# A change to a kernel

A Trainium2 kernel in raw Bass. Each change is traced through the code before it is run; then its result is given, and at the end why.

## The inputs

From the reference program:

~~~python
D_MODEL = 1024
BATCH = 1
SEQ = 128
DEPTH = 1
DEC_BATCH = 1
DEC_SEQ = 512
PAST_LEN = 128
GRID_W = 64
SSD_EXPAND = 2
SSD_D_INNER = SSD_EXPAND * D_MODEL
SSD_HEADDIM = 64
SSD_HEADS = SSD_D_INNER // SSD_HEADDIM
SSD_GROUPS = 8
D_STATE = 128
CONV_W = 5
CHUNK = 128
XBC_DIM = SSD_D_INNER + 2 * SSD_GROUPS * D_STATE
N_HEADS = 16
N_KV_HEADS = 4
HEAD_DIM = D_MODEL // N_HEADS
Q_BLOCK = 128
ROPE_THETA = 10000.0
N_KEYS = 128
N_EXPERTS = N_KEYS * N_KEYS
PEER_HEADS = 8
PEER_TOPK = 16
PEER_DQ = 256
TOK_BLOCK = 128
EPS = 1e-6
IN_SIZES = (SSD_D_INNER, XBC_DIM, SSD_HEADS, SSD_HEADS, N_HEADS * HEAD_DIM,
            N_KV_HEADS * HEAD_DIM, N_KV_HEADS * HEAD_DIM, D_MODEL, D_MODEL)
IN_DIM = SSD_D_INNER + XBC_DIM + 2 * SSD_HEADS + N_HEADS * HEAD_DIM + 2 * N_KV_HEADS * HEAD_DIM + 2 * D_MODEL
kernel_name = "hybrid_ssd_gqa_peer_diffusion_step"
~~~

The reference program's inputs, by name, type and shape:

~~~text
x_prompt: float32 [1, 128, 1024]
x_sample: float32 [1, 512, 1024]
cache_k: float32 [1, 1, 128, 4, 64]
cache_v: float32 [1, 1, 128, 4, 64]
state_ssm_fwd: float32 [1, 1, 32, 64, 128]
state_ssm_bwd: float32 [1, 1, 32, 64, 128]
c: float32 [1, 1024]
c_ctx: float32 [1024]
w_ada: float32 [1, 1024, 6144]
b_ada: float32 [1, 6144]
norm1_w: float32 [1, 1024]
norm2_w: float32 [1, 1024]
w_in: float32 [1, 1024, 9792]
conv_w: float32 [1, 5, 4096]
conv_b: float32 [1, 4096]
a_log_f: float32 [1, 32]
a_log_b: float32 [1, 32]
dt_bias_f: float32 [1, 32]
dt_bias_b: float32 [1, 32]
d_skip: float32 [1, 32]
ssd_norm_w: float32 [1, 2048]
w_ssd_out: float32 [1, 2048, 1024]
q_norm_w: float32 [1, 64]
k_norm_w: float32 [1, 64]
w_attn_out: float32 [1, 1024, 1024]
w_o: float32 [1, 1024, 1024]
w_pq: float32 [1, 1024, 2048]
peer_keys: float32 [1, 8, 2, 128, 128]
peer_u: float32 [1, 16384, 1024]
peer_v: float32 [1, 16384, 1024]
final_norm_w: float32 [1024]
~~~

## The kernel

This version passes the check below. Parts that the changes do not touch are left out, as marked.

~~~python
from contextlib import ExitStack
import concourse.bass as bass
from concourse import mybir
F32 = mybir.dt.float32
F32R = mybir.dt.float32r
U32 = mybir.dt.uint32
BF16 = mybir.dt.bfloat16
ALU = mybir.AluOpType
ACT = mybir.ActivationFunctionType
AX = mybir.AxisListType
P = 128
D = 1024
KD = D // P
T = 640
NT = T // P
TH = T // 2
EPS = 1e-6
UC = 256
HEADS, HP, NS, GROUPS = 32, 64, 128, 8
HPG = HEADS // GROUPS
DI = HEADS * HP
NH, NKV, HD = 16, 4, 64
# ... lines 23 to 27 left out
TD = T - TS
# ... lines 29 to 31 left out
PAD = CW // 2
WC = P + PAD + 4 * P
# ... lines 34 to 36 left out
N_ZG = 16
# ... lines 38 to 50 left out
U_ZG = U_AT + N_AT
U_SO = U_ZG + N_ZG
# ... lines 53 to 60 left out
class Stream:
    def __init__(self, nc, K):
        self.nc, self.K = nc, K
    def load(self, sp, n, slot):
        K = self.K
# ... lines 66 to 69 left out
    def hi(self, act, n, slot, tensor_through=True):
        K = self.K
        act.wait_ge(K.w_loaded[slot], (n - slot + 2) * 8)
        if tensor_through:
            act.wait_ge(K.hilo_free, n + 1)
        self.nc.scalar.activation(K.whi[slot][:, :], K.raw[slot][:, :], ACT.Copy).then_inc(K.w_hi_done, 1)
    def lo(self, dve, n, slot):
        K = self.K
        dve.wait_ge(K.w_hi_done, n + 1)
        self.nc.vector.tensor_tensor(K.wlo[slot][:, :], K.raw[slot][:, :], K.whi[slot][:, :].bitcast(F32),
                                     ALU.subtract).then_inc(K.w_lo_done, 1)
    def ready(self, pe, n):
        pe.wait_ge(self.K.w_lo_done, n + 1)
def mm3(nc, out, lhs, rhs, first, last):
    (lh, ll), (rh, rl) = lhs, rhs
    nc.tensor.matmul(out, lh, rh, start=first, stop=False)
    nc.tensor.matmul(out, lh, rl, start=False, stop=False)
    return nc.tensor.matmul(out, ll, rh, start=False, stop=last)
def phase_modulate(nc, K, ctx):
    S = Stream(nc, K)
    sem = K.phase_semaphores(ctx)
    sb = lambda n, s, d=F32: ctx.enter_context(nc.sbuf_tensor(n, s, d))
# ... lines 92 to 98 left out
    ssq = sb("ssq", [P, NT])
# ... lines 100 to 115 left out
    sq_done = sem("m_sq"); ms_done = sem("m_ms"); rt_done = sem("m_rt"); rstd_done = sem("m_rstd")
    xn_done = sem("m_xn"); xT_done = sem("m_xT"); xT_ev = sem("m_xT_ev"); dt_mm = sem("m_dt_mm"); dt_ev = sem("m_dt_ev"); hf_done = sem("m_hf"); hhi_done = sem("m_hhi"); hlo_done = sem("m_hlo")
    dtw_in = sem("m_dtw_in"); dtw_hi = sem("m_dtw_hi"); dtw_lo = sem("m_dtw_lo")
    row_done = sem("m_row_done"); col_done = sem("m_col"); modc_done = sem("m_modc"); scale_done = sem("m_scale")
# ... lines 120 to 223 left out
    K.x_turned, K.ada_taken, K.steps_split, K.steps_moved, K.lows_done = xT_done, ada_used, dtw_lo, dt_ev, hlo_done
    K.steps_mm, K.masks_made = dt_mm, iota_done
    @block.tensor
    def _(pe):
# ... lines 228 to 260 left out
        wh, wl = (x[0][:, :].rearrange("p (k c) -> p k c", k=KD) for x in (K.whi, K.wlo))
# ... lines 262 to 273 left out
def phase_tokens(nc, K, ctx):
    S = Stream(nc, K)
    sem = K.phase_semaphores(ctx)
    sb = lambda n, s, d=F32: ctx.enter_context(nc.sbuf_tensor(n, s, d))
    PAIRS = N_TOK // 2
    QH, KH = 8, NKV
    PARTS = (3, 4, 2, 5)
    ps, ps_row = K.bank[0:NT], K.bank[NT]
# ... lines 282 to 295 left out
    ss = [sb(f"q_ss{i}", [P, QH]) for i in range(2)]
# ... lines 297 to 308 left out
    bc = lambda ap: ap.partition_broadcast(P).rearrange("p o h -> p (o h)")
# ... lines 310 to 454 left out
    def _(dve):
# ... lines 456 to 462 left out
        def normed(i, t):
# ... lines 464 to 496 left out
            for f, (j, op) in enumerate(((0, ALU.subtract), (1, ALU.add))):
                link(nc.vector.tensor_tensor(t1[:, 0:n], a, tab(0, j), ALU.mult))
                link(nc.vector.tensor_tensor(t2[:, 0:n], b, tab(1, 1 - j), ALU.mult))
                last = nc.vector.tensor_tensor(qo[:, :, :, f, :], t1[:, 0:n], t2[:, 0:n], op)
# ... lines 501 to 562 left out
    def _(pe):
        K.enter(pe)
        def rows(b):
            for j in range(4):
                pe.wait_ge(ada_in[j], 16 * (b + 1))
            for kd in range(KD):
                for j in range(4):
                    nc.tensor.matmul(ps_row[32 * j:32 * j + 2, b % 2 * UC:(b % 2 + 1) * UC], K.silu_c[:, kd, :],
                                     ada[j][:, kd * UC:(kd + 1) * UC], start=(kd == 0), stop=(kd == KD - 1))
            pe.drain().then_inc(ada_used, 1)
# ... lines 573 to 589 left out
        def first_piece():
# ... lines 591 to 593 left out
            wh, wl = (x[0][:, :].rearrange("p (k c) -> p k c", k=KD)[:, :, 0:P] for x in (K.whi, K.wlo))
# ... lines 595 to 598 left out
        def unit(u):
            i, s = u // 2, u % 2
            S.ready(pe, u)
            wh, wl = (x[s][:, :].rearrange("p (k c) -> p k c", k=KD) for x in (K.whi, K.wlo))
# ... lines 603 to 646 left out
def phase_attention(nc, K, ctx):
    S = Stream(nc, K)
    sem = K.phase_semaphores(ctx)
    sb = lambda n, s, d=F32: ctx.enter_context(nc.sbuf_tensor(n, s, d))
    SCALE = float(HD) ** -0.5
    STEPS = [(hp, qt) for hp in range(NH // 2) for qt in range(1, NT)]
# ... lines 653 to 702 left out
    def _(pe):
        def qk(j):
# ... lines 705 to 707 left out
            def score(e, at, n, q_tile, key):
                rows = slice(64 * e, 64 * e + 64)
# ... lines 710 to 730 left out
        def pv(i):
            hp, half = PARTS[i]
            kv = slice((hp // 2) * HD, (hp // 2 + 1) * HD)
            rows = [slice(64 * e, 64 * e + 64) for e in range(2)]
# ... lines 735 to 743 left out
        def piece(p):
# ... lines 745 to 750 left out
            wh, wl = (x[u % 2][:, :].rearrange("p (k c) -> p k c", k=KD) for x in (K.whi, K.wlo))
# ... lines 752 to 838 left out
        K.last_output = lambda dve: output(len(PARTS) - 1)
        K.last_convolution = last_convolution
# ... lines 841 to 891 left out
        K.last_silu = lambda act: silu(GROUPS - 1)
        K.leave(act)
    K.last_store, K.xc_out = (lambda sp: store_xc(sp, GROUPS - 1)), xc_out
    K.all_sums, K.outputs_copied = pv_done, oev
def phase_attn_out(nc, K, ctx):
    S = Stream(nc, K)
    sem = K.phase_semaphores(ctx)
    sb = lambda n, s, d=F32: ctx.enter_context(nc.sbuf_tensor(n, s, d))
    oT = [sb(f"g_oT{i}", [P, KD, T], F32R) for i in range(2)]
    yb = [sb(f"g_yb{i}", [P, 4, TH]) for i in range(2)]
    ps = [[ctx.enter_context(nc.psum_tensor(f"g_ps{s}{i}", [P, TH], F32)) for i in range(4)] for s in range(2)]
    oh_done = sem("g_oh"); ol_done = sem("g_ol"); mm_done = sem("g_mm"); ev_done = sem("g_ev")
    out_done = [sem("g_out0"), sem("g_out1")]
# ... lines 905 to 923 left out
    def _(pe):
        K.enter(pe)
        for i in range(N_AT):
# ... lines 927 to 930 left out
            wh, wl = (x[s][:, :].rearrange("p (k c) -> p k c", k=KD) for x in (K.whi, K.wlo))
# ... lines 932 to 976 left out
    K.yb_evicted, K.yb_out = ev_done, out_done
def phase_ssd(nc, K, ctx):
    S = Stream(nc, K)
    sem = K.phase_semaphores(ctx)
    sb = lambda n, s, d=F32: ctx.enter_context(nc.sbuf_tensor(n, s, d))
    pb = lambda n, s: ctx.enter_context(nc.psum_tensor(n, s, F32))
    XW = HPG * HP
    STEPS = GROUPS * NT
# ... lines 985 to 995 stand in the diff
    gtr, ltr = sb("s_gtr", [P, P], F32R), sb("s_ltr", [P, P], F32R)
    rTb_done = sem("s_rTb_done"); dA_hi, dA_lo, masks_r = sem("s_dA_hi"), sem("s_dA_lo"), sem("s_masks_r")
    stl = sb("s_stl", [P, P]); stu = sb("s_stu", [P, P])
    A = sb("s_A", [P, HPG, P]); B = sb("s_B", [P, HPG, P])
# ... lines 1000 to 1008 stand in the diff
    tr_mm, xb_done, xs_done, st_mm, st_done = sem("s_tr"), sem("s_xb_done"), sem("s_xs_done"), sem("s_stmm"), sem("s_st_done")
    pv_in = [sem("s_pv_in0"), sem("s_pv_in1")]
    pv_done, pv_step, s_out = sem("s_pv_done"), sem("s_pv_step"), sem("s_s_out")
    rT_done, T_mm, sc_mm, E_done, ml_done = sem("s_rT_done"), sem("s_T"), sem("s_sc"), sem("s_E_done"), sem("s_ml")
    A_done, B_done, PM, M_done = sem("s_A_done"), sem("s_B_done"), sem("s_PM"), sem("s_M_done")
# ... lines 1014 to 1019 stand in the diff
        return ap.unsqueeze(len(ap.shape)).to_broadcast(list(ap.shape) + [n])
    def decay(row, c, g):
        return K.decay[:, row, 4 * g + c * HEADS:4 * g + c * HEADS + HPG]
# ... lines 1023 to 1028 left out
    def pieces_of(q):
        return PIECES[pieces_by(q - 1):pieces_by(q)]
# ... lines 1031 to 1034 left out
    def ssd_steps(q):
        a = q if q < STEPS else None
        b = q - NT if NT <= q < NT + STEPS else None
        f = q - NT - 1 if NT + 1 <= q < NT + 1 + STEPS else None
        return a, b, f
    block = K.block
# ... lines 1041 to 1046 stand in the diff
                sp.wait_ge(tr_mm, NT * (g - 1))
            sp.dma_start(xx[g % 2][:, :, :].rearrange("p m t -> p (m t)"), K.xc_dram[g, :, 0:2 * WC]).then_inc(xx_in[g % 2], 16)
            if g >= 3:
                sp.wait_ge(y_mm, NT * (g - 2))
            sp.dma_start(bc[g % 3][:, :, :].rearrange("p m t -> p (m t)"), K.xc_dram[g, :, 2 * WC:4 * WC]).then_inc(bc_in[g % 3], 16)
        def load_states(g):
            if g >= 2:
                sp.wait_ge(y_mm, NT * (g - 1))
            sp.dma_start(pv[g % 2][:, 0, 0, :], K.state_f[:, 4 * g:4 * g + HPG, :].rearrange("p h d -> p (h d)")).then_inc(pv_in[g % 2], 16)
            sp.dma_start(pv[g % 2][:, 3, 1, :], K.state_b[:, 4 * g:4 * g + HPG, :].rearrange("p h d -> p (h d)")).then_inc(pv_in[g % 2], 16)
        def store_states(g):
            sp.wait_ge(st_done, NT * g + NT)
            sp.dma_start(K.out_new_sf[:, 4 * g:4 * g + HPG, :], heads(st[:, 0, 0, :])).then_inc(s_out, 16)
            sp.dma_start(K.out_new_sb[:, 4 * g:4 * g + HPG, :], heads(st[:, 0, 1, :])).then_inc(s_out, 16)
        def store_y(f):
            g, c = f // NT, f % NT
            sp.wait_ge(gz_done, f + 1)
            if g:
                sp.wait_ge(y_out[c], 16 * g)
            sp.dma_start(K.y_dram[c * P:(c + 1) * P, g * XW:(g + 1) * XW], zst[g % 2][:, c, :]).then_inc(y_out[c], 16)
        def store_piece(u, i):
            if u % 2 and i % 2:
                m = u // 2 * 2 + i // 2
                sp.wait_ge(g_copied, m + 1)
                sp.dma_start(K.gate_dram[m], gst[m % 2][:, :, :].rearrange("p a t -> p (a t)")).then_inc(g_out[m % 2], 16)
        load_group(0)
        load_states(0)
        load_group(1)
# ... lines 1075 to 1081 stand in the diff
                load_states(q // NT)
            if q % NT == 1 and 1 <= q // NT <= GROUPS:
                store_states(q // NT - 1)
            if q >= 1:
                for u, i in pieces_of(q - 1):
                    store_piece(u, i)
                f = ssd_steps(q - 1)[2]
                if f is not None:
                    store_y(f)
# ... lines 1091 to 1101 stand in the diff
        K.enter(pool)
        pool.wait_ge(par_in, 16)
# ... lines 1104 to 1113 left out
        def carry(g, n):
# ... lines 1115 to 1118 left out
            pool.wait_ge(st_done, NT * g + (ORDER.index(c) + 1))
            if n:
                pool.wait_ge(pv_done, 6 * g + n)
# ... lines 1122 to 1125 left out
            nc.gpsimd.tensor_tensor(v[:, to - 1, d, :], v[:, to - 1, d, :], st[:, c, d, :], ALU.add).then_inc(pv_done, 1)
# ... lines 1127 to 1157 left out
    def _(pe):
# ... lines 1159 to 1194 left out
        def outputs(f):
            g, c = f // NT, f % NT
            if f:
                pe.wait_ge(y_done, f)
            if c:
                if 4 * g + c > 1:
                    pe.wait_ge(t3_done, 4 * g + (c - 1))
                pe.wait_ge(pv_done, 6 * g + (c + 2))
                nc.tensor.matmul(ps_so[:, :, :], bc[g % 3][:, 1, c0(c):c0(c) + P], pv[g % 2][:, c - 1], start=True, stop=True)
            pe.wait_ge(M_done, f + 1)
            for h in range(HPG):
                mm = nc.tensor.matmul(ps_y[:, h * HP:(h + 1) * HP], M[f % 2][:, h, :], xb[g % 2][:, c, h * HP:(h + 1) * HP],
                                      start=True, stop=True)
            mm.then_inc(y_mm, 1)
        def piece(u, i):
# ... lines 1210 to 1212 left out
            wh, wl = (x[s][:, :].rearrange("p (k c) -> p k c", k=KD) for x in (K.whi, K.wlo))
            if s == 0:
                n, tc = u // 2 * NT + i, slice(i * P, (i + 1) * P)
# ... lines 1216 to 1222 stand in the diff
                m, half = i // 2, i % 2
                n = u // 2 * 2 + m
                if half == 0 and n:
                    pe.wait_ge(g_copied, n)
                cols = slice(m * P, (m + 1) * P)
                for k in range(4 * half, 4 * half + 4):
                    for lhs, rhs, first, last in ((wh, K.hT[0], k == 0, False), (wh, K.hT[1], False, False),
                                                  (wl, K.hT[0], False, k == KD - 1)):
                        for h in range(2):
                            mm = nc.tensor.matmul(ps_g[:, h, 0:TH], lhs[:, k, cols], rhs[:, k, h * TH:(h + 1) * TH],
# ... lines 1233 to 1239 stand in the diff
                between(b)
            if q == 0:
                pe.wait_ge(K.yb_evicted, 4 * (N_AT - 1))
            for u, i in todo[:split_point(todo)]:
# ... lines 1244 to 1246 left out
            if 1 <= q <= STEPS:
                states(q - 1)
            if f is not None:
                outputs(f)
            if a is not None:
# ... lines 1252 to 1257 stand in the diff
        K.enter(act)
        nc.scalar.activation(dAh[:, :, :], K.dtA[:, :, :], ACT.Copy).then_inc(dA_hi, 1)
        nc.scalar.activation(gtr[:, :], K.tri_gt[:, :], ACT.Copy).then_inc(masks_r, 1)
        nc.scalar.activation(ltr[:, :], K.tri_lt[:, :], ACT.Copy).then_inc(masks_r, 1)
        act.wait_ge(dA_lo, 1)
        def token_major(a):
            g, c = a // NT, ORDER[a % NT]
            act.wait_ge(tr_mm, a + 1)
            if a % NT == 0 and g >= 2:
                act.wait_ge(y_mm, NT * (g - 1))
                act.wait_ge(xd_done, NT * (g - 1))
            nc.scalar.activation(xb[g % 2][:, c, :], ps_tr, ACT.Copy).then_inc(xb_done, 1)
        def chunk_states(a):
            g, k = a // NT, a % NT
            act.wait_ge(st_mm, a + 1)
            if g and k == 0:
                act.wait_ge(pv_done, 6 * g - 5)
            if g and k == 1:
                act.wait_ge(pv_done, 6 * g)
            if g and k == 4:
                act.wait_ge(s_out, 32 * g)
            nc.scalar.activation(st[:, ORDER[k]], ps_st[:, :, :], ACT.Copy).then_inc(st_done, 1)
# ... lines 1280 to 1286 left out
        def exps(b):
            act.wait_ge(T_mm, b + 1)
            if b >= 2:
                act.wait_ge(y_mm, b - 1)
            nc.scalar.activation(M[b % 2][:, :, :], ps_T[:, :, :], ACT.Exp).then_inc(E_done, 1)
        def evacuate(u, i):
            if u % 2 == 0:
                n = u // 2 * NT + i
                act.wait_ge(z_mm, n + 1)
                z = zst[u // 2 % 2]
                if u >= 4:
# ... lines 1298 to 1304 stand in the diff
                    nc.scalar.activation(z[:, :, :], z[:, :, :], ACT.Silu).then_inc(z_silu, 1)
            elif i % 2:
                n = u // 2 * 2 + i // 2
                act.wait_ge(g_mm, n + 1)
                if n >= 2:
                    act.wait_ge(g_out[n % 2], 16 * (n // 2))
                nc.scalar.activation(gst[n % 2][:, :, :], ps_g[:, :, 0:TH], ACT.Copy).then_inc(g_copied, 1)
                if i == 3:
                    act.sem_inc(K.hilo_free, 1)
        def squares(f):
            g, c = f // NT, f % NT
            act.wait_ge(gz_done, f + 1)
# ... lines 1317 to 1325 stand in the diff
                    backward_rT(b + 1)
            for u, i in todo[:split_point(todo)]:
                evacuate(u, i)
            if ssd_steps(q - 1)[2] is not None:
                squares(ssd_steps(q - 1)[2])
# ... lines 1331 to 1333 left out
                token_major(a)
            for u, i in todo[split_point(todo):]:
# ... lines 1336 to 1341 stand in the diff
        K.enter(dve)
        dve.wait_ge(dA_hi, 1)
# ... lines 1344 to 1353 left out
        def masks(b):
# ... lines 1355 to 1358 left out
            nc.vector.tensor_tensor(stu[:, :], ps_sc, K.tri_ge[:, :], ALU.mult).then_inc(ml_done, 1)
        def mix(b):
            g, c = b // NT, b % NT
            dve.wait_ge(ml_done, b + 1)
            at = 4 * g + HEADS
            nc.vector.tensor_tensor(B[:, :, :], stu[:, :].unsqueeze(1).to_broadcast([P, HPG, P]),
                                    per_head(K.dt[:, c, at:at + HPG], P), ALU.mult).then_inc(B_done, 1)
# ... lines 1366 to 1371 left out
        def finish(f):
            g, c = f // NT, f % NT
            dve.wait_ge(y_mm, f + 1)
            dve.wait_ge(xd_done, f + 1)
            if f:
                dve.wait_ge(gz_done, f)
            y = xd[f % 2]
            if c:
                at = 4 * g + c * HEADS
                nc.vector.tensor_tensor(t3[:, :, :].rearrange("p a (h d) -> p a h d", h=HPG),
                                        ps_so[:, :, :].rearrange("p a (h d) -> p a h d", h=HPG),
                                        per_head(K.decay[:, 0:4:3, at:at + HPG], HP), ALU.mult).then_inc(t3_done, 1)
                nc.vector.tensor_tensor(y[:, :], ps_y[:, 0:XW], xd[f % 2][:, :], ALU.add).then_inc(y_step, 1)
                dve.wait_ge(t3_done, 4 * g + c)
                dve.wait_ge(y_step, 8 * g + (2 * c - 1))
                nc.vector.tensor_tensor(y[:, :], y[:, :], t3[:, 0, :], ALU.add).then_inc(y_step, 1)
                dve.wait_ge(y_step, 8 * g + 2 * c)
                nc.vector.tensor_tensor(y[:, :], y[:, :], t3[:, 1, :], ALU.add).then_inc(y_done, 1)
            else:
                nc.vector.tensor_tensor(y[:, :], ps_y[:, 0:XW], xd[f % 2][:, :], ALU.add).then_inc(y_done, 1)
# ... lines 1392 to 1398 stand in the diff
            if b is not None:
                masks(b)
            if f is not None:
                finish(f)
            if a is not None:
                weighted(a)
            if b is not None:
# ... lines 1406 to 1412 stand in the diff
    sb = lambda n, s, d=F32: ctx.enter_context(nc.sbuf_tensor(n, s, d))
    GW = HPG * HP
    NK = DI // P
    with ExitStack() as gate_ctx:
        ga0 = gate_ctx.enter_context(nc.sbuf_tensor("o_ga0", [P, 2, T], F32))
    K.merged_hi_last = sb("o_mhl", [P, 2, T], F32R)
# ... lines 1419 to 1433 stand in the diff
    mm_done = sem("o_mm"); sig_done = sem("o_sig"); scaled = sem("o_scaled"); other = sem("o_other"); added = sem("o_added")
    def merged_high_of(c):
        return K.merged_hi[:, 2 * c:2 * c + 2, :] if c < 3 else K.merged_hi_last[:, :, :]
# ... lines 1437 to 1442 left out
    block = K.block
    @block.sync
# ... lines 1445 to 1464 stand in the diff
        for c in range(4):
            if c:
                S.load(sp, U_SO + 2 * c + 3, 1)
            S.load(sp, U_SO + 2 * c + 4, 0)
# ... lines 1469 to 1473 left out
    def _(pe):
        K.enter(pe)
        pe.sem_inc(K.so_free, 8)
        def token_factors():
            pe.wait_ge(diag_done, NT)
            for t in range(NT):
# ... lines 1480 to 1486 stand in the diff
            g = k // 2
# ... lines 1488 to 1495 stand in the diff
                    mm = nc.tensor.transpose(tr_bank(k, b)[:, at:at + P], y[g % 3][:, t, (k % 2) * P:(k % 2 + 1) * P], K.ident[:, :])
                mm.then_inc(tr_done, 1)
        def product(kk, s, m, wh, wl):
            k, cols = kk % KD, slice(m * P, (m + 1) * P)
            for lhs, rhs, f, l in ((wh, K.yT[0], kk == 0, False), (wh, K.yT[1], False, False), (wl, K.yT[0], False, kk == NK - 1)):
                for h in range(2):
                    mm = nc.tensor.matmul(ps[s][2 * m + h][:, 0:TH], lhs[:, k, cols], rhs[:, kk, h * TH:(h + 1) * TH], start=f, stop=l)
            return mm
# ... lines 1504 to 1518 stand in the diff
                pe.drain().then_inc(K.hilo_free, 1)
            if kk + 2 < NK:
# ... lines 1521 to 1526 stand in the diff
                    for k in range(KD):
                        mm = product(half * KD + k, c % 2, m, *weights(half))
# ... lines 1529 to 1533 left out
    def _(pool):
        K.enter(pool)
        pool.wait_ge(row_done, 2)
# ... lines 1537 to 1543 left out
    def _(act):
        K.enter(act)
        def high(k):
            for b in range(2):
                act.wait_ge(tr_done, 2 * k + b + 1)
                nc.scalar.activation(K.yT[0][:, k, columns(b)], tr_bank(k, b)[:, 0:width(b)], ACT.Copy, scale=wc[:, k:k + 1]).then_inc(hi_done, 1)
# ... lines 1550 to 1569 stand in the diff
                S.hi(act, 2 * c + (U_SO + 2), 0)
            act.wait_ge(ld[s], 48 * (c // 2) + 48)
            nc.scalar.activation(gb[s][:, :, :], gb[s][:, :, :], ACT.Sigmoid).then_inc(sig_done, 1)
# ... lines 1573 to 1581 left out
    def _(dve):
        K.enter(dve)
        def low(k):
            for b in range(2):
                dve.wait_ge(hi_done, 2 * k + b + 1)
                nc.vector.scalar_tensor_tensor(K.yT[1][:, k, columns(b)], tr_bank(k, b)[:, 0:width(b)], wc[:, k:k + 1],
                                               K.yT[0][:, k, columns(b)].bitcast(F32), ALU.mult, ALU.subtract).then_inc(lo_done, 1)
        def merged_low(c):
# ... lines 1590 to 1603 stand in the diff
            s = c % 2
            if c:
                S.lo(dve, 2 * c + (U_SO + 2), 0)
# ... lines 1607 to 1613 left out
            for b in range(4):
                v = ga[s][:, b // 2, (b % 2) * TH:(b % 2 + 1) * TH]
                nc.vector.tensor_tensor(v, v, ps[s][b][:, 0:TH], ALU.mult).then_inc(K.so_free, 1)
# ... lines 1617 to 1624 left out
    K.all_products, K.merged_split = mm_done, ml
def phase_mix_out(nc, K, ctx):
    S = Stream(nc, K)
    sem = K.phase_semaphores(ctx)
    sb = lambda n, s, d=F32: ctx.enter_context(nc.sbuf_tensor(n, s, d))
    high = lambda k: K.merged_hi[:, k, :] if k < 6 else K.merged_hi_last[:, k - 6, :]
# ... lines 1631 to 1638 left out
    ss = sb("x_ss", [P, NT])
    ps = [ctx.enter_context(nc.psum_tensor(f"x_ps{t}", [P, 2 * UC], F32)) for t in range(NT)]
# ... lines 1641 to 1643 left out
    r_done = sem("x_r"); xn_done = sem("x_xn"); tr_done = sem("x_tr"); hf_done = sem("x_hf_done"); hh = sem("x_hh"); hl = sem("x_hl")
# ... lines 1645 to 1667 left out
    def _(pe):
# ... lines 1669 to 1678 left out
        for n in range(U_O, U_PQ):
            i, s = (n - U_O) // 2, n % 2
            S.ready(pe, n)
            wh, wl = (w[s][:, :].rearrange("p (k c) -> p k c", k=KD) for w in (K.whi, K.wlo))
# ... lines 1683 to 1706 left out
    def _(act):
        K.enter(act)
        def squares(t):
            act.wait_ge(res, NT + t + 1)
            if t >= 2:
                act.wait_ge(tr_done, 2 * (t - 1))
            nc.scalar.activation(xn[t % 2], x[:, t, :], ACT.Square, accum_out=ss[:, t:t + 1]).then_inc(sq_done, 1)
# ... lines 1714 to 1716 left out
        def modulated(t):
            for h in range(2):
                n = half(t, h)
                act.wait_ge(tr_done, n + 1)
                for k in range(4):
                    kd = 4 * h + k
                    nc.scalar.activation(hf(t)[:, kd, :], ps_x[n % 3][:, k, :], ACT.Identity,
                                         scale=K.mul2[:, kd, group(t):group(t) + 1],
# ... lines 1725 to 1782 left out
def phase_route(nc, K, ctx):
    S = Stream(nc, K)
    sem = K.phase_semaphores(ctx)
    sb = lambda n, s, d=F32: ctx.enter_context(nc.sbuf_tensor(n, s, d))
# ... lines 1787 to 1802 left out
    BLOCKS = [(0, 1, 3, 8), (24, 4, 4, 4), (40, 8, 8, 1), (48, 0, 1, 16)]
    ps_S = ctx.enter_context(nc.psum_tensor("r_psS", [P, 2, TS], F32))
    ps_D = [ctx.enter_context(nc.psum_tensor(f"r_psD{m}", [P, TD], F32)) for m in range(2)]
    ps = [ps_S[:, 0, :], ps_D[0][:, :], ps_S[:, 1, :], ps_D[1][:, :]]
# ... lines 1807 to 1819 left out
    tr_done = sem("r_tr"); ev_done = sem("r_ev")
# ... lines 1821 to 1851 left out
    def _(pe):
        K.enter(pe)
        def queries(h, s):
# ... lines 1855 to 1857 left out
            wh, wl = (w[s][:, :].rearrange("p (k c) -> p k c", k=KD) for w in (K.whi, K.wlo))
# ... lines 1859 to 2041 left out
def phase_gates(nc, K, ctx):
    sem = K.phase_semaphores(ctx)
    sb = lambda n, s, d=F32: ctx.enter_context(nc.sbuf_tensor(n, s, d))
    TB, Q, HOT = 64, 8, 3
    STEPS, BLOCKS = TB // Q, TD // TB
# ... lines 2047 to 2053 left out
    ps = [[ctx.enter_context(nc.psum_tensor(f"e_ps{u}{i}", [P, Q // 2, P], F32)) for i in range(2)] for u in range(2)]
# ... lines 2055 to 2058 left out
    K.ae_in = sem("p_ae_in"); K.ve_in = [sem("p_ve_in0"), sem("p_ve_in1")]
    K.gate_products, K.gates_copied, K.rows_copied, K.last_gates = mm_done, ev_done, row_done, stage[(BLOCKS - 1) % 2]
    block = K.block
    @block.sync
    def _(sp):
# ... lines 2064 to 2070 left out
        for b in range(G_PAIRED):
            sp.wait_ge(ev_done, 2 * STEPS * (b + 1))
            rows = K.g_pairs[:, :, b].rearrange("n j i t -> j n (i t)")
# ... lines 2074 to 2099 left out
    def _(pe):
        K.enter(pe)
        def rows(t):
            if t:
                pe.wait_ge(row_done, 2 * t)
            for k in range(KD):
                o = ps_h[k // 4][:, k % 4, :]
                nc.tensor.matmul(o, K.h2S[0][:, k, t * P:(t + 1) * P], identr[:, :], start=True, stop=False)
                mm = nc.tensor.matmul(o, K.h2S[1][:, k, t * P:(t + 1) * P], identr[:, :], start=False, stop=True)
            mm.then_inc(row_mm, 1)
# ... lines 2110 to 2141 left out
def phase_experts(nc, K, ctx):
    sem = K.phase_semaphores(ctx)
    sb = lambda n, s, d=F32: ctx.enter_context(nc.sbuf_tensor(n, s, d))
    TB = 64
# ... lines 2146 to 2151 left out
    OUTS = [(t, d) for t in range(NTD) for d in range(2)]
# ... lines 2153 to 2162 left out
    ss = sb("p_ss", [P, NT])
# ... lines 2164 to 2169 left out
    ps_y = [ctx.enter_context(nc.psum_tensor(f"p_py{i}", [P, 512], F32)) for i in range(len(OUTS))]
# ... lines 2171 to 2177 left out
    y_mm = sem("p_y_mm")
    dot_done = sem("p_dot"); sg_done = sem("p_sg_done"); sw_done = sem("p_sw_done"); v_done = sem("p_v_done"); zeroed = sem("p_zero")
    scaled = sem("p_scaled"); summed = sem("p_summed"); sq_done = sem("p_sq_done"); ms_done = sem("p_ms"); rt_done = sem("p_rt")
    r_done = sem("p_r"); o_done = sem("p_o"); out = sem("p_out")
# ... lines 2182 to 2272 left out
    def _(pe):
        K.enter(pe)
        def hidden(r):
            slot = slot_of(u_unit(r))
            pe.wait_ge(K.w_lo_done, u_unit(r) + 1)
            wh, wl = (x[slot][:, :].rearrange("p (k c) -> p k c", k=KD) for x in (K.whi, K.wlo))
# ... lines 2279 to 2372 left out
    def _(dve):
# ... lines 2374 to 2382 left out
        def gated(n, a):
            dve.wait_ge(g_in[n % 2], 32 * (n // 2 + 1))
            for c in range(2):
                rows = a[:, c, :].rearrange("p (b t) -> p b t", t=TB)
# ... lines 2387 to 2491 left out
def run_phase(nc, K, phase, begins=True, ends=True):
    if begins:
        K.new_ctx, K.new_sems, K.phases_left = ExitStack(), [], K.phases_run
        K.phases_run += 1
    phases_left, sem_ctx, sems = K.phases_left, K.new_ctx, K.new_sems
    def phase_semaphores(ctx):
        def sem(name):
            sems.append(sem_ctx.enter_context(nc.semaphore(name)))
            return sems[-1]
        return sem
    def clear_previous(pool):
        if begins:
            for s in K.previous_sems:
                pool.sem_clear(s)
    def enter(engine):
        if begins and phases_left:
            engine.wait_ge(K.left, 5 * phases_left)
    def leave(engine):
        if ends:
            engine.drain().then_inc(K.left, 1)
    K.phase_semaphores, K.clear_previous, K.enter, K.leave = phase_semaphores, clear_previous, enter, leave
    with ExitStack() as ctx:
        phase(nc, K, ctx)
    if ends:
        K.previous_ctx.close()
        K.previous_ctx, K.previous_sems = K.new_ctx, K.new_sems
def build(nc, K):
    ctx = ExitStack()
    with ctx:
        sb = lambda n, s, d=F32: ctx.enter_context(nc.sbuf_tensor(n, s, d))
        sem = lambda n: ctx.enter_context(nc.semaphore(n))
        K.raw = [sb(f"w_raw{i}", [P, 8 * UC]) for i in range(2)]
        K.whi = [sb(f"w_hi{i}", [P, 8 * UC], F32R) for i in range(2)]
        K.wlo = [sb(f"w_lo{i}", [P, 8 * UC], F32R) for i in range(2)]
        K.w_loaded = [sem("w_loaded0"), sem("w_loaded1")]
        K.previous_ctx, K.previous_sems = ExitStack(), []
        K.left, K.phases_run = sem("phases_left"), 0
        K.block = ctx.enter_context(nc.Block())
        K.w_hi_done, K.w_lo_done, K.hilo_free = (sem(n) for n in ("w_hi_done", "w_lo_done", "hilo_free"))
        K.ident, K.ones, K.iota = sb("ident", [P, P]), sb("ones", [P, P]), sb("iota", [P, P])
        K.tri_le, K.tri_gt, K.tri_ge, K.tri_lt = (sb(n, [P, P]) for n in ("tri_le", "tri_gt", "tri_ge", "tri_lt"))
# ... lines 2533 to 2538 stand in the diff
            K.hT = [h_ctx.enter_context(nc.sbuf_tensor(f"hT{i}", [P, KD, T], F32R)) for i in range(2)]
            with ExitStack() as o:
                K.QT = o.enter_context(nc.sbuf_tensor("QT", [P, KD, T], F32))
                with ExitStack() as kv:
# ... lines 2543 to 2545 left out
                    with ExitStack() as banks:
                        K.bank = [K.pieces[:, 0, :], K.pieces[:, 1, :]]
                        K.bank += [banks.enter_context(nc.psum_tensor(f"t_bank{i}", [P, 2 * UC], F32)) for i in range(2, 8)]
                        run_phase(nc, K, phase_modulate, ends=False)
# ... lines 2550 to 2569 stand in the diff
            K.h2S = [s.enter_context(nc.sbuf_tensor(f"h2S{i}", [P, KD, TS], F32R)) for i in range(2)]
            K.h32 = s.enter_context(nc.sbuf_tensor("h32", [P, KD, TD], F32))
            run_phase(nc, K, phase_mix_out, begins=False)
            K.slotsT = s.enter_context(nc.sbuf_tensor("slotsT", [P, 3, TD], F32))
# ... lines 2574 to 2577 left out
        run_phase(nc, K, phase_experts, begins=False)
# ... lines 2579 to 2582 left out
def kernel(**inputs):
# ... lines 2584 to 2588 left out
    w_in = a["w_in"][0]
    z, xs, bc, cc, dtw, qkv, ga, gb = np.split(w_in, [2048, 4096, 5120, 6144, 6208, 7744, 8768], axis=1)
# ... lines 2591 to 2629 left out
    K = Shared()
# ... lines 2631 to 2638 left out
        setattr(K, name, nc.dram_tensor(name, shape, F32, kind="Internal").ap())
# ... lines 2640 to 2645 left out
~~~

## The check

Each version is built for the chip and then run in the instruction-level simulator with its race detector on. The run must end, and the outputs must be finite and agree with the reference within bounds. A version can fail by a data race, a semaphore race, a deadlock, NaN or inf, wrong values, a read of memory that it has not written, or a refusal by the build. The simulator fills memory that was never written with NaN and refuses most reads of bytes that still belong to an earlier tile.

## Change 1, to the kernel above

~~~diff
--- before.py
+++ after.py
@@ -985,11 +985,9 @@
     ORDER = [4, 3, 2, 1, 0]
     SLOTQ = STEPS + NT + 1
     c0 = lambda c: 0 if c == 0 else P + PAD + (c - 1) * P
-    xx = [sb(f"s_xx{i}", [P, 2, WC]) for i in range(2)]
-    bc = [sb(f"s_bc{i}", [P, 2, WC]) for i in range(3)]
+    zst = [sb(f"s_zst{i}", [P, NT, UC]) for i in range(2)]
     xb = [sb(f"s_xb{i}", [P, NT, XW + NS]) for i in range(2)]
     xs = [sb(f"s_xs{i}", [P, 2, XW]) for i in range(2)]
-    st = sb("s_st", [P, NT, 2, XW])
     pv = [sb(f"s_pv{i}", [P, 4, 2, XW]) for i in range(2)]
     rT = sb("s_rT", [P, 2, 2, HPG, P], F32R)
     dAh = sb("s_dAh", [P, NT, 64], F32R)
@@ -1000,9 +998,15 @@
     M = [sb(f"s_M{i}", [P, HPG, P]) for i in range(2)]
     t3 = sb("s_t3", [P, 2, XW]); xd = [sb(f"s_xd{i}", [P, XW]) for i in range(2)]
     dsk = sb("s_dsk", [P, HEADS])
-    zst = [sb(f"s_zst{i}", [P, NT, UC]) for i in range(2)]; gst = [sb(f"s_gst{i}", [P, 2, TH]) for i in range(2)]
-    ps_z = pb("s_pz", [P, UC]); ps_trs = pb("s_ptr", [P, XW + 2 * NS]); ps_T = pb("s_pT", [P, HPG, P]); ps_so = pb("s_pso", [P, 2, XW])
-    ps_st = pb("s_pst", [P, 2, XW]); ps_y = pb("s_py", [P, XW])
+    st = sb("s_st", [P, NT, 2, XW]); gst = [sb(f"s_gst{i}", [P, 2, TH]) for i in range(2)]
+    bc = [sb(f"s_bc{i}", [P, 2, WC]) for i in range(2)]
+    rows_at = (nc.sbuf_base + 31) // 32 * 32
+    xx = [sb(f"s_xx{i}", [P, 2, WC]) for i in range(2)]
+    bc += [sb("s_bc2", [P, 2, WC])]
+    K.y_rows = [nc.alloc_sbuf_tensor_at(f"o_y{i}", [P, NT, XW], F32, offset=rows_at + i * 4 * NT * XW) for i in range(3)]
+    K.merged_hi = nc.alloc_sbuf_tensor_at("o_mh", [P, 6, T], F32R, offset=rows_at)
+    ps_z = pb("s_pz", [P, 512]); ps_T = pb("s_pT", [P, HPG, P]); ps_so = pb("s_pso", [P, 2, XW]); ps_y = pb("s_py", [P, 512])
+    ps_st = pb("s_pst", [P, 2, XW]); ps_trs = pb("s_ptr", [P, XW + 2 * NS])
     ps_g = pb("s_pg", [P, 2, 512])
     ps_tr, ps_sc = ps_trs[:, 0:XW + NS], ps_trs[:, XW + NS:XW + 2 * NS]
     par_in = sem("s_par"); xx_in = [sem("s_xx_in0"), sem("s_xx_in1")]; bc_in = [sem(f"s_bc_in{i}") for i in range(3)]
@@ -1014,6 +1018,7 @@
     y_mm, xd_done, t3_done, y_step, y_done = sem("s_y"), sem("s_xd_done"), sem("s_t3_done"), sem("s_y_step"), sem("s_y_done")
     y_out = [sem(f"s_y_out{c}") for c in range(NT)]
     z_mm, z_copied, z_silu, gz_done, sq_done = sem("s_zmm"), sem("s_zcp"), sem("s_zsilu"), sem("s_gz"), sem("s_sq_done")
+    K.y_in = [sem(f"o_y_in{i}") for i in range(3)]; K.w_in = sem("o_w_in")
     g_mm, g_copied, g_out = sem("s_gmm"), sem("s_gcp"), [sem("s_gout0"), sem("s_gout1")]
     heads = lambda ap: ap.rearrange("p (h d) -> p h d", d=HP)
     def per_head(ap, n):
@@ -1041,6 +1046,7 @@
     @block.sync
     def _(sp):
         K.enter(sp)
+        sp.dma_start(K.norm_cols[:, :], K.ssd_norm_w).then_inc(K.w_in, 16)
         sp.dma_start(dsk[:, :], K.d_skip.partition_broadcast(P).rearrange("p o h -> p (o h)")).then_inc(par_in, 16)
         def load_group(g):
             if g >= 2:
@@ -1075,7 +1081,16 @@
         for s in range(2):
             sp.wait_ge(K.yb_out[s], 16 * N_AT // 2)
         S.load(sp, U_ZG + 3, 1)
-        for q in range(SLOTQ + 1):
+        def load_rows(g):
+            for c in range(NT):
+                sp.wait_ge(y_out[c], 16 * (g + 1))
+            sp.dma_start(K.y_rows[g % 3][:, :, :], K.y_dram[:, g * XW:(g + 1) * XW].rearrange("(t p) c -> p t c", p=P)).then_inc(K.y_in[g % 3], 16)
+        for q in range(SLOTQ):
+            if q == STEPS + 2:
+                sp.wait_ge(tr_mm, STEPS)
+                sp.wait_ge(y_mm, NT * (GROUPS - 2))
+                for g in range(3):
+                    load_rows(g)
             if q % NT == 0 and 1 <= q // NT and q // NT + 1 < GROUPS:
                 load_group(q // NT + 1)
             if q % NT == 0 and 1 <= q // NT < GROUPS:
@@ -1091,11 +1106,7 @@
                 for u in last_pieces(q - 1):
                     if u + 4 <= N_ZG + 2:
                         S.load(sp, U_ZG + u + 4, u % 2)
-        sp.wait_ge(s_out, GROUPS * 32)
-        for c in range(NT):
-            sp.wait_ge(y_out[c], GROUPS * 16)
-        for s in range(2):
-            sp.wait_ge(g_out[s], GROUPS * 16)
+        K.store_last_y, K.load_y_rows = (lambda sp: store_y(STEPS - 1)), load_rows
         K.leave(sp)
     @block.gpsimd
     def _(pool):
@@ -1216,7 +1227,7 @@
                 if n:
                     pe.wait_ge(z_copied, n)
                 for k in range(KD):
-                    mm = mm3(nc, ps_z[:, :], (K.hT[0][:, k, tc], K.hT[1][:, k, tc]), (wh[:, k, :], wl[:, k, :]),
+                    mm = mm3(nc, ps_z[:, 0:UC], (K.hT[0][:, k, tc], K.hT[1][:, k, tc]), (wh[:, k, :], wl[:, k, :]),
                              k == 0, k == KD - 1)
                 mm.then_inc(z_mm, 1)
             else:
@@ -1233,7 +1244,7 @@
                                                   start=first, stop=last)
                 if half:
                     mm.then_inc(g_mm, 1)
-        for q in range(SLOTQ):
+        for q in range(SLOTQ - 1):
             a, b, f = ssd_steps(q)
             todo = pieces_of(q)
             if b is not None:
@@ -1252,6 +1263,7 @@
                 transposes(a)
             for u, i in todo[split_point(todo):]:
                 piece(u, i)
+        K.last_chunk = lambda pe: outputs(STEPS - 1)
         K.leave(pe)
     @block.scalar
     def _(act):
@@ -1298,7 +1310,7 @@
                     f = n - 2 * NT
                     act.wait_ge(sq_done, f + 1)
                     act.wait_ge(y_out[i], 16 * (f // NT + 1))
-                nc.scalar.activation(z[:, i, :], ps_z[:, :], ACT.Copy).then_inc(z_copied, 1)
+                nc.scalar.activation(z[:, i, :], ps_z[:, 0:UC], ACT.Copy).then_inc(z_copied, 1)
                 if i == NT - 1:
                     act.sem_inc(K.hilo_free, 1)
                     act.wait_ge(z_copied, n + 1)
@@ -1317,9 +1329,9 @@
             nc.scalar.activation(xd[f % 2][:, :], zst[g % 2][:, c, :], ACT.Square, accum_out=K.ssq[:, c, g:g + 1]).then_inc(sq_done, 1)
         backward_rT(0)
         S.hi(act, U_ZG + 1, 1)
-        for q in range(SLOTQ + 1):
+        for q in range(SLOTQ):
             a, b, f = ssd_steps(q)
-            todo = pieces_of(q) if q < SLOTQ else []
+            todo = pieces_of(q)
             if b is not None:
                 exps(b)
                 if b + 1 < STEPS:
@@ -1336,6 +1348,7 @@
                 evacuate(u, i)
             for u in last_pieces(q):
                 S.hi(act, U_ZG + u + 2, u % 2)
+        K.last_squares = lambda act: squares(STEPS - 1)
         K.leave(act)
     @block.vector
     def _(dve):
@@ -1392,7 +1405,7 @@
             dve.wait_ge(y_done, f + 1)
             dve.wait_ge(z_silu, g + 1)
             nc.vector.tensor_tensor(zst[g % 2][:, c, :], y[:, :], zst[g % 2][:, c, :], ALU.mult).then_inc(gz_done, 1)
-        for q in range(SLOTQ + 1):
+        for q in range(SLOTQ - 1):
             a, b, f = ssd_steps(q)
             if q == 1:
                 S.lo(dve, U_ZG + 1, 1)
@@ -1406,7 +1419,10 @@
                 mix(b)
             for u in last_pieces(q - 1):
                 S.lo(dve, U_ZG + u + 2, u % 2)
+        K.last_finish = lambda dve: finish(STEPS - 1)
         K.leave(dve)
+    K.states_out, K.states_carried, K.gates_out, K.squares_done = s_out, pv_done, g_out, sq_done
+    K.states_copied, K.scores_masked, K.y_stepped, K.t3_scaled = st_done, ml_done, y_step, t3_done
 def phase_ssd_out(nc, K, ctx):
     S = Stream(nc, K)
     sem = K.phase_semaphores(ctx)
@@ -1419,15 +1435,13 @@
     ga = [ga0, sb("o_ga1", [P, 2, T])]
     gb = [sb(f"o_gb{i}", [P, 2, T]) for i in range(2)]
     mb = [sb(f"o_mb{i}", [P, 2, T]) for i in range(2)]
-    wc = sb("o_wc", [P, NK]); ss = sb("o_ss", [P, NT]); rrow = sb("o_rrow", [P, T])
-    with ExitStack() as rows_ctx:
-        y = [rows_ctx.enter_context(nc.sbuf_tensor(f"o_y{i}", [P, NT, GW], F32)) for i in range(3)]
-    K.merged_hi = sb("o_mh", [P, 6, T], F32R)
+    wc, y = K.norm_cols, K.y_rows
+    ss = sb("o_ss", [P, NT]); rrow = sb("o_rrow", [P, T])
     ps = [[ctx.enter_context(nc.psum_tensor(f"o_ps{s}{i}", [P, 512], F32)) for i in range(4)] for s in range(2)]
     diag = mb[1][:, 0, :].rearrange("p (t c) -> p t c", t=NT)
     HALF = (slice(0, 3), slice(3, NT))
     ld = [sem("o_ld0"), sem("o_ld1")]
-    y_in = [sem(f"o_y_in{i}") for i in range(3)]; w_in = sem("o_w_in")
+    y_in, w_in = K.y_in, K.w_in
     ss_done = sem("o_ss_done"); ms_done = sem("o_ms"); rt_done = sem("o_rt"); r_done = sem("o_r"); diag_done = sem("o_diag_done")
     row_mm = sem("o_row_mm"); row_done = sem("o_row"); tr_done = sem("o_tr"); hi_done = sem("o_hi"); lo_done = sem("o_lo")
     mh = sem("o_mh_done"); ml = sem("o_ml_done")
@@ -1445,20 +1459,19 @@
     def _(sp):
         K.enter(sp)
         def rows(g):
-            if g >= 3:
-                sp.wait_ge(tr_done, 4 * (g - 2))
-            sp.dma_start(y[g % 3][:, :, :], K.y_dram[:, g * GW:(g + 1) * GW].rearrange("(t p) c -> p t c", p=P)).then_inc(y_in[g % 3], 16)
+            sp.wait_ge(tr_done, 4 * (g - 2))
+            K.load_y_rows(g)
         def block_dmas(c, s):
             sp.dma_start(ga[s][:, :, :], K.gate_dram[2 * c:2 * c + 2].rearrange("m p t -> p m t")).then_inc(ld[s], 16)
             sp.dma_start(gb[s][:, :, :], K.gate_dram[KD + 2 * c:KD + 2 * c + 2].rearrange("m p t -> p m t")).then_inc(ld[s], 16)
             sp.dma_start(mb[s][:, :, :], K.yb_dram[2 * c:2 * c + 2].rearrange("m p t -> p m t")).then_inc(ld[s], 16)
-        rows(0)
-        sp.dma_start(wc[:, :], K.ssd_norm_w).then_inc(w_in, 16)
-        rows(1)
-        rows(2)
+        K.store_last_y(sp)
         S.load(sp, U_SO + 3, 1)
         for g in range(3, GROUPS):
             rows(g)
+        for s in range(2):
+            sp.wait_ge(K.gates_out[s], GROUPS * 16)
+        sp.wait_ge(K.squares_done, GROUPS * NT)
         block_dmas(0, 0)
         sp.wait_ge(row_mm, 1)
         block_dmas(1, 1)
@@ -1480,7 +1493,7 @@
                 for h in range(2):
                     a, b = max(t * P, h * TH), min((t + 1) * P, (h + 1) * TH)
                     if a < b:
-                        mm = nc.tensor.matmul(ps[1][2 + h][:, a - h * TH:b - h * TH], K.ones[:, :], diag[:, t, a - t * P:b - t * P],
+                        mm = nc.tensor.matmul(ps[1][h][:, a - h * TH:b - h * TH], K.ones[:, :], diag[:, t, a - t * P:b - t * P],
                                               start=True, stop=True)
             mm.then_inc(row_mm, 1)
         def transposes(k):
@@ -1488,8 +1501,9 @@
             pe.wait_ge(y_in[g % 3], 16 * (g // 3 + 1))
             if k >= 2:
                 pe.wait_ge(lo_done, 2 * (k - 1))
-            if k == 1:
-                pe.wait_ge(row_done, 2)
+            if k == 0:
+                pe.wait_ge(K.states_copied, GROUPS * NT)
+                pe.wait_ge(K.scores_masked, GROUPS * NT)
             for b in range(2):
                 for t in range(HALF[b].start, HALF[b].stop):
                     at = (t - HALF[b].start) * P
@@ -1504,15 +1518,20 @@
         def weights(half):
             return [x[half][:, :].rearrange("p (k c) -> p k c", k=KD) for x in (K.whi, K.wlo)]
         transposes(0)
-        token_factors()
         transposes(1)
+        K.last_chunk(pe)
         for kk in range(NK):
             half = kk // KD
             if kk % KD == 0:
                 S.ready(pe, U_SO + half)
             pe.wait_ge(lo_done, 2 * kk + 2)
             for m in range(2):
+                if kk == 0 and m == 1:
+                    pe.wait_ge(K.t3_scaled, GROUPS * (NT - 1))
+                    pe.wait_ge(K.y_stepped, 2 * GROUPS * (NT - 1) - 1)
                 mm = product(kk, 0, m, *weights(half))
+            if kk == NK - 2:
+                token_factors()
             if kk == NK - 1:
                 mm.then_inc(mm_done, 1)
             if kk % KD == KD - 1:
@@ -1521,6 +1540,8 @@
                 transposes(kk + 2)
         for c in range(1, 4):
             pe.wait_ge(K.so_free, 4 * c + 4)
+            if c == 1:
+                pe.wait_ge(row_done, 2)
             for half in range(2):
                 S.ready(pe, 2 * c + (U_SO + half))
                 for m in range(2):
@@ -1550,20 +1571,23 @@
         def merged_high(c):
             act.wait_ge(added, c + 1)
             nc.scalar.activation(merged_high_of(c), K.merged[:, 2 * c:2 * c + 2, :], ACT.Copy).then_inc(mh, 1)
-        act.wait_ge(ms_done, 1)
-        nc.scalar.activation(ss[:, :], ss[:, :], ACT.Sqrt).then_inc(rt_done, 1)
-        act.wait_ge(r_done, 1)
-        for t in range(NT):
-            nc.scalar.activation(diag[:, t, :], K.ident[:, :], ACT.Copy, scale=ss[:, t:t + 1]).then_inc(diag_done, 1)
         act.wait_ge(w_in, 16)
-        high(0)
+        for k in range(NK):
+            high(k)
+            if k == 1:
+                K.last_squares(act)
+            if k == 3:
+                act.wait_ge(ms_done, 1)
+                nc.scalar.activation(ss[:, :], ss[:, :], ACT.Sqrt).then_inc(rt_done, 1)
+            if k == 4:
+                act.wait_ge(r_done, 1)
+                for t in range(NT):
+                    nc.scalar.activation(diag[:, t, :], K.ident[:, :], ACT.Copy, scale=ss[:, t:t + 1]).then_inc(diag_done, 1)
+            if k == 12:
+                S.hi(act, U_SO + 2, 0)
         act.wait_ge(row_mm, 1)
         for h in range(2):
-            nc.scalar.activation(rrow[:, h * TH:(h + 1) * TH], ps[1][2 + h][:, 0:TH], ACT.Copy).then_inc(row_done, 1)
-        for k in range(1, NK):
-            high(k)
-            if k == 12:
-                S.hi(act, U_SO + 2, 0)
+            nc.scalar.activation(rrow[:, h * TH:(h + 1) * TH], ps[1][h][:, 0:TH], ACT.Copy).then_inc(row_done, 1)
         for c in range(4):
             s = c % 2
             if c:
@@ -1590,14 +1614,22 @@
             dve.wait_ge(mh, c + 1)
             nc.vector.tensor_tensor(K.merged_lo[:, 2 * c:2 * c + 2, :], K.merged[:, 2 * c:2 * c + 2, :],
                                     merged_high_of(c).bitcast(F32), ALU.subtract).then_inc(ml, 1)
-        nc.vector.tensor_reduce(ss[:, :], K.ssq[:, :, :], axis=AX.X, op=ALU.add).then_inc(ss_done, 1)
-        dve.wait_ge(ss_done, 1)
-        nc.vector.tensor_scalar(ss[:, :], ss[:, :], 1.0 / DI, EPS, ALU.mult, ALU.add).then_inc(ms_done, 1)
-        dve.wait_ge(rt_done, 1)
-        nc.vector.reciprocal(ss[:, :], ss[:, :]).then_inc(r_done, 1)
         dve.wait_ge(w_in, 16)
+        dve.wait_ge(K.states_out, GROUPS * 32)
+        dve.wait_ge(K.states_carried, GROUPS * 6)
         for k in range(NK):
             low(k)
+            if k == 1:
+                K.last_finish(dve)
+                S.lo(dve, U_SO + 1, 1)
+            if k == 2:
+                dve.wait_ge(K.squares_done, GROUPS * NT)
+                nc.vector.tensor_reduce(ss[:, :], K.ssq[:, :, :], axis=AX.X, op=ALU.add).then_inc(ss_done, 1)
+                dve.wait_ge(ss_done, 1)
+                nc.vector.tensor_scalar(ss[:, :], ss[:, :], 1.0 / DI, EPS, ALU.mult, ALU.add).then_inc(ms_done, 1)
+            if k == 3:
+                dve.wait_ge(rt_done, 1)
+                nc.vector.reciprocal(ss[:, :], ss[:, :]).then_inc(r_done, 1)
             if k == 14:
                 S.lo(dve, U_SO + 2, 0)
         for c in range(4):
@@ -2533,6 +2565,7 @@
         K.mul1, K.add1, K.mul2, K.add2 = (sb(n, [P, KD, 2]) for n in ("mul1", "add1", "mul2", "add2"))
         K.silu_c = sb("silu_c", [P, KD, 2])
         K.ssq = sb("ssd_ssq", [P, NT, GROUPS])
+        K.norm_cols = sb("ssd_norm_cols", [P, DI // P])
         K.dt, K.dtA = sb("dt", [P, NT, 64]), sb("dtA", [P, NT, 64])
         K.decay = sb("decay", [P, 6, NT * HEADS])
         with ExitStack() as h_ctx:
@@ -2550,20 +2583,20 @@
                         run_phase(nc, K, phase_tokens, begins=False)
                     run_phase(nc, K, phase_attention, ends=False)
                 run_phase(nc, K, phase_attn_out, begins=False)
-            run_phase(nc, K, phase_ssd)
+            run_phase(nc, K, phase_ssd, ends=False)
         K.so_free = sem("so_free")
         with ExitStack() as m:
             K.merged = m.enter_context(nc.sbuf_tensor("merged", [P, KD, T], F32))
         K.merged_lo = sb("merged_lo", [P, KD, T], F32R)
         with ExitStack() as yc:
             K.yT = [yc.enter_context(nc.sbuf_tensor(f"yT{i}", [P, DI // P, T], F32R)) for i in range(2)]
-            run_phase(nc, K, phase_ssd_out, ends=False)
+            run_phase(nc, K, phase_ssd_out, begins=False, ends=False)
         K.h2D = [sb(f"h2D{i}", [P, KD, TD], F32R) for i in range(2)]
         flat = K.merged[:, :, :].rearrange("p k t -> p (k t)")
         K.hrow, K.ysum = (flat[:, i * NTS * D:(i + 1) * NTS * D].rearrange("p (t d) -> p t d", t=NTS) for i in range(2))
         K.sidx, K.sgate = (flat[:, 4 * D + i * NTS * SLOTS:4 * D + (i + 1) * NTS * SLOTS].bitcast(d).rearrange("p (t s) -> p t s", t=NTS)
                            for i, d in enumerate((U32, F32)))
-        K.g_out = [sem("g_out0"), sem("g_out1")]
+        K.g_out = [sem("gate_rows0"), sem("gate_rows1")]
         K.gathered = [sem(f"gathered{b}") for b in range(RING)]
         with ExitStack() as s:
             v_at = nc.sbuf_base
~~~

### Trace

1. Hunks in order.
- SSD allocation: `zst` moves first; `st`, `gst`, `bc`, `xx` move last. `K.y_rows` and `K.merged_hi` alias `xx` and `bc[2]`. PSUM tensors are reordered.
- `K.y_in`, `K.w_in` are created early, and the norm columns load into `K.norm_cols`.
- sync: `load_rows(0..2)` at q == 42; loop shortened to 46 trips; final waits removed; last store exported.
- PE, ACT, DVE: loops shortened; the last chunk, squares and finish exported.
- Output phase: rows reuse, new waits, token factors moved to kk == 14 and into `ps[1][h]`, the ss chain interleaved.
- Phases: `phase_ssd` has `ends=False` and `phase_ssd_out` has `begins=False`, so the barrier goes. One semaphore pair is renamed.

2. Do the aliases fit? WC = 128+2+512 = 642, so each `xx`/`bc` tensor is 5136 bytes. `y_rows` takes 3*5*256*4 = 15360 bytes, and `merged_hi` 6*640*4 = 15360. `xx` twice plus `bc[2]` is at least 15408. They fit.

3. Is the early row load ordered? STEPS = 40, and `load_rows` at q=42 waits `tr_mm` 40 and `y_mm` 30. `tr_mm` is also what the xx reload trusts. `bc[2]` serves g = 2 and 5, and group 5 ends at f=29, so `y_mm` 30 covers it. Stores issued by then reach f=34, so `y_out[c]` >= 48 is reachable. Each store waits `y_out[c]` at 16*g before adding another 16, so these waits are not ambiguous. This closes.

4. Does every engine still get its trips? f = q-6. PE and DVE end at q=44, f=38, and the exported calls supply f=39. The sync engine at q=45 stores f=38, and `store_last_y` stores 39. ACT's `squares` at q=45 handles 38; `last_squares` handles 39. DVE's `S.lo` for `last_pieces(44)` would run at q=45, which is gone; `S.lo(dve, U_SO + 1, 1)` after low(1) is exactly u=15 (U_ZG+17). That fits the last piece (15,3) standing in trip 44, though `pieces_by` is left out.

5. Is there a cycle? PE: transposes(0), transposes(1), outputs(39). The latter needs `y_done` 39 and `M_done` 40, both from DVE/Pool work before this. ACT high(0), high(1) need `tr_done` 4. DVE low(1) needs `hi_done` 4, then finish(39) needs `y_mm` 40. ACT squares(39) needs `gz_done` 40. PE at kk=0, m=1 waits `t3_scaled` 32 and `y_stepped` 63-8 = 55: 2*8*4-1 = 63 is the actual target. The count corrects to 63: finish makes two `y_step` increments for each of 32 chunks, 64 in all, and the 63rd is the last read of `ps_y`. It is reachable. The ss chain: low(2), `squares_done` 40, ms; ACT after high(3), Sqrt; DVE after low(3), reciprocal; ACT after high(4), diag. No cycle.

6. Which banks meet? Allocation order gives `ps_z` 0, `ps_T` 1, `ps_so` 2, `ps_y` 3, `ps_st` 4, `ps_trs` 5, `ps_g` 6 and 7. The output phase has `ps[0]` on 0-3 and `ps[1]` on 4-7, assuming allocation upwards. Product (0, m=0) writes 0 and 1 after `lo_done` 2, which follows high(0) on ACT, hence ACT's loop. Banks 2 and 3 are held by step 5's waits. transposes(0) waits `states_copied` 40 and `scores_masked` 40, the readers of banks 4 and 5.

7. What protects banks 6 and 7 for transposes(1)? `tr_bank` is left out, but the removed `if k == 1: pe.wait_ge(row_done, 2)`, with token factors then in `ps[1][2 + h]`, indicates odd k uses `ps[1][2]` and `[3]`, i.e. `ps_g`. The last reader is ACT's `activation(gst[n % 2]..., ps_g...)` for n=15, incrementing `g_copied` to 16. PE waits only `g_copied` 15, before n=15's matmuls. transposes(1) waits just `y_in[0]` 16, whose DMA was issued at q=42. `scores_masked` comes from DVE. high(0) follows the copy on ACT, but transposes(1) does not wait for high(0). So PE can write banks 6 and 7 while ACT reads them. The Trainium skill's PSUM page says such bank-and-quadrant overlap raises a collision and must be semaphore-guarded. This is a finding, conditional on the hidden `tr_bank`.

8. What lies under `yT[0]`? Base B holds `hT[0]` and `hT[1]`, 20480 bytes each, up to B+40960. `zst[0]` is first in the SSD phase, at B+40960, and `zst[1]` at B+46080, 5120 bytes. After the close, `merged` and then `merged_lo` take B to B+20480, so `yT[0]` spans B+20480 to B+61440. A k column is 2560 bytes. k 0-7 cover `hT[1]`, whose PE readers precede the transposes in program order. k 8, 9 cover `zst[0]`; k 10, 11 cover `zst[1]`.

9. Are the stores from `zst[1]` finished at high(10)? Group 7 (f = 35..39) lives in `zst[1]`. Its stores raise `y_out[c]` to 128. high(10) waits `tr_done` 21; transposes(10) waits `y_in[2]` 32, the DMA of `load_rows(5)`. That waits `y_out[c]` >= 96 only. Only `load_rows(7)` waits 128, and this gates k=14. `high(10)` and `high(11)` write bytes that the group 7 stores read, for example chunk 4 at offset 4096 of `zst[1]`, inside column 11. Could queue order on sync save it? `store_last_y` is issued before rows(3), and the DMA page of the Trainium skill says that within one queue of one SDMA engine, when a later descriptor completes, an earlier one has finished reading; with 128 partitions outermost, the stores and `load_rows(5)` use the same 16 engines. `gz_done` and `squares_done` concern DVE and ACT, not the DMA. The removed final `y_out` waits of `GROUPS * 16`, plus the barrier, formerly covered this. The suspicion closes through the full `y_in[2]` count that transposes(10) waits for.

10. Does `zst[0]` close? Group 6 stores reach 112, and each group 7 store waits `y_out[c]` 112 before issue; all are issued before rows(3), whose DMA gates k=6. It closes for k 8 and 9.

11. Others. Token factors at kk=14 write banks 4 and 5 after `lo_done` 30, so low(14) has read them. Products for c=1 wait `row_done` 2. DVE's low waits `states_out` 256 and `states_carried` 48 before writing `yT[1]`. Gate stores are awaited through `gates_out` 128 before the reloads. These close.

12. Ranking: the first met is transposes(1) against ACT's last `ps_g` copy. These are unordered accesses. Counts and cycles showed no deadlock. The forecast is a data race.

Verdict before the run: it fails with a data race (chance of passing: 10 in 100).

### Result

The version failed with a data race.

~~~text
PsumBankConflict: PSUM bank conflict (core 0): Activation READ(s_pg) and the earlier PE WRITE(o_ps12) both use PSUM bank 6, partitions 0-31, and nothing orders them: the earlier instruction is PE instruction #5942 and engine Activation is only synchronized with PE instructions through #5929.
Prior Instruction I-12502 :  PE Matmult out=[dt.float32@o_ps12_set+256:[[512, 128], [1, 128]]] in=[dt.float32@ident_set:[[128, 128], [1, 128]], dt.float32@o_y0_6567_set+640:[[1280, 128], [1, 128]]] start_tensor_calc=True stop_tensor_calc=True is_transpose=True tile_size=(128, 128) tile_position=(0, 0)  update:S[o_tr]++1
Current Instruction I-11273 : ACT Activation wait:S[s_gout1]>=112 out=[dt.float32@s_gst1_set:[[640, 128], [1, 640]]] in=[dt.float32@s_pg_set:[[1024, 128], [512, 2], [1, 320]], 0, 1, 0] func=ActivationFunctionType.Copy  update:S[s_gcp]++1
~~~

## Trying a fix

Step 7: PE instruction #5942 is transposes(1) into `o_ps12`, bank 6; ACT's read of `s_pg` is unordered. PE must wait for `g_copied` 16. Mended too: `low(1)`, which overwrites chunk 4 of `xb[1]` before `outputs(39)` reads it; waits for step 9's `zst[1]` stores are added as well.

~~~diff
--- before.py
+++ after.py
@@ -1424,4 +1424,5 @@
     K.states_out, K.states_carried, K.gates_out, K.squares_done = s_out, pv_done, g_out, sq_done
     K.states_copied, K.scores_masked, K.y_stepped, K.t3_scaled = st_done, ml_done, y_step, t3_done
+    K.gate_parts_copied, K.y_stored = g_copied, y_out
 def phase_ssd_out(nc, K, ctx):
     S = Stream(nc, K)
@@ -1505,4 +1506,6 @@
                 pe.wait_ge(K.states_copied, GROUPS * NT)
                 pe.wait_ge(K.scores_masked, GROUPS * NT)
+            if k == 1:
+                pe.wait_ge(K.gate_parts_copied, 2 * GROUPS)
             for b in range(2):
                 for t in range(HALF[b].start, HALF[b].stop):
@@ -1574,4 +1577,7 @@
         act.wait_ge(w_in, 16)
         for k in range(NK):
+            if k == 10:
+                for c in range(NT):
+                    act.wait_ge(K.y_stored[c], GROUPS * 16)
             high(k)
             if k == 1:
@@ -1619,7 +1625,8 @@
         dve.wait_ge(K.states_carried, GROUPS * 6)
         for k in range(NK):
+            if k == 1:
+                K.last_finish(dve)
             low(k)
             if k == 1:
-                K.last_finish(dve)
                 S.lo(dve, U_SO + 1, 1)
             if k == 2:
~~~

Eight gate units give two copies each, so 16 is the last read of `ps_g`. Five `y_out` counts of 128 close `zst[1]` before `high(10)`. `finish(39)` before `low(1)` waits for `y_mm` 40; PE reaches it without any `lo_done`, so no cycle appears. The store of chunk 39 follows `gz_done` 40, independent of `high(10)`. The remaining risk is a reader on left-out lines or another overlap that the first fault hid. Chance of passing: 73 in 100.

The patched version passed the check.

The pass confirms the order of `transposes(1)` after the last gate copy; the patched version was not run on a chip. It cures the fault, and gives up the overlap of `low(1)` with PE's last chunk. The hunks for `high(10)` and `low(1)` were not tested alone. "before `outputs(39)` reads it" is too strong: the two were unordered, so either could come first.

## Why change 1 failed

PE's own `pe.wait_ge(g_copied, n)` stops at 15. Before the change, `leave` drained every engine and `enter` waited on `K.left`; `ends=False` with `begins=False` removed that. The deciding rule comes from the Trainium skill's PSUM page: two engines on one bank and quadrant need ordering. A chip does not arbitrate. If the two overlap there, it raises `PSUM_COLLISION` and readers mostly get wrong data.

The trace in hindsight. Step 7 decided it: it inferred odd k's banks from a removed wait because `tr_bank` is left out, and the run bore it out. Step 8 holds by the printed layout.

Step 11 is false: "DVE's low waits `states_out` 256 and `states_carried` 48 before writing `yT[1]`. ... These close." Those waits cover state stores and carries, not PE's read in `outputs(39)`. By the printed sizes `xb[1]` starts at B+58880, so its chunk 4 starts at B+65024, and `low(1)` writes B+64000 to B+66560. Nothing printed put that write after the read in `outputs(39)`. The patched version does, because `finish(39)` waits for `y_mm` 40 first.

To carry over. When a phase barrier is removed, list for every reused PSUM bank and SBUF byte range the last access by each engine and DMA, including work postponed past the boundary, and find what orders it before the first new access: for example a semaphore wait, direct or by way of another engine, and for a DMA one that counts its full completion.
